# A change to a kernel

A Trainium2 kernel in Tile for eight cores. Each change is traced through the code before it is run; then its result is given, and at the end why.

## The inputs

From the reference program:

~~~python
D_MODEL = 1024
BATCH = 1
SEQ = 1024
DEPTH = 1
DEC_BATCH = 1
DEC_SEQ = 512
PAST_LEN = 128
ATTN_WIDTH = D_MODEL // 2
CONV_WIDTH = D_MODEL - ATTN_WIDTH
HEAD_DIM = 64
N_HEADS = ATTN_WIDTH // HEAD_DIM
N_KV_HEADS = 2
KV_GROUP = N_HEADS // N_KV_HEADS
KV_WIDTH = N_KV_HEADS * HEAD_DIM
IN_WIDTH = ATTN_WIDTH + 2 * KV_WIDTH + 2 * CONV_WIDTH
CONV_K = 31
GRID_W = 64
ROPE_THETA = 10000.0
AXIS_DIM = HEAD_DIM // 2
Q_BLOCK = 128
N_EXPERTS = 16
EXPERT_FF = 2 * D_MODEL
CAPACITY_FACTOR = 2
EPS = 1e-6
kernel_name = "hymba_attn_conformer_ec_moe_encoder"
_drawn_inputs = setup_float32
def setup_float32(seed: int = 0) -> dict:
    key = jax.random.key(0)
    ks = jax.random.split(key, 20)
    f32 = jnp.float32
    def nrm(k, shape, scale):
        return jax.random.normal(k, shape, f32) * scale
    def gain(k, shape):
        return 1.0 + 0.02 * jax.random.normal(k, shape, f32)
    return {
        "x_prompt": nrm(ks[0], (BATCH, SEQ, D_MODEL), 1.0),
        "x_sample": nrm(ks[1], (DEC_BATCH, DEC_SEQ, D_MODEL), 1.0),
        "attn_norm_g": gain(ks[2], (DEPTH, D_MODEL)),
        "w_in": nrm(ks[3], (DEPTH, D_MODEL, IN_WIDTH), D_MODEL ** -0.5),
        "q_norm_g": gain(ks[4], (DEPTH, HEAD_DIM)),
        "k_norm_g": gain(ks[5], (DEPTH, HEAD_DIM)),
        "conv_dw_w": nrm(ks[6], (DEPTH, CONV_K, CONV_WIDTH), CONV_K ** -0.5),
        "conv_dw_b": nrm(ks[7], (DEPTH, CONV_WIDTH), 0.02),
        "conv_ln_g": gain(ks[8], (DEPTH, CONV_WIDTH)),
        "conv_ln_b": nrm(ks[9], (DEPTH, CONV_WIDTH), 0.02),
        "attn_out_g": gain(ks[10], (DEPTH, ATTN_WIDTH)),
        "conv_out_g": gain(ks[11], (DEPTH, CONV_WIDTH)),
        "w_out": nrm(ks[12], (DEPTH, D_MODEL, D_MODEL), D_MODEL ** -0.5),
        "ffn_norm_g": gain(ks[13], (DEPTH, D_MODEL)),
        "w_router": nrm(ks[14], (DEPTH, D_MODEL, N_EXPERTS), D_MODEL ** -0.5),
        "w_gate": nrm(ks[15], (DEPTH, N_EXPERTS, D_MODEL, EXPERT_FF), D_MODEL ** -0.5),
        "w_up": nrm(ks[16], (DEPTH, N_EXPERTS, D_MODEL, EXPERT_FF), D_MODEL ** -0.5),
        "w_down": nrm(ks[17], (DEPTH, N_EXPERTS, EXPERT_FF, D_MODEL), EXPERT_FF ** -0.5),
    }
def setup_float32(seed=0):
    import zlib
    import numpy as np
    out = dict(_drawn_inputs(seed))
    spreads = {}
    factors = {'q_norm_g': 4.269,
     'k_norm_g': 3.853,
     'conv_ln_g': 4.043,
     'conv_ln_b': 4.695,
     'attn_out_g': 4.389,
     'conv_out_g': 4.23,
     'ffn_norm_g': 4.272}
    for name, (base, spread) in spreads.items():
        noise = np.random.default_rng([zlib.crc32(name.encode()), seed]).standard_normal(out[name].shape)
        drawn = base * np.exp(spread * noise) if base else spread * noise
        out[name] = __import__('jax').numpy.asarray(drawn.astype(out[name].dtype))
    for name, factor in factors.items():
        out[name] = (out[name] * factor).astype(out[name].dtype)
    return out
def setup_inputs():
    return {k: jnp.asarray(v).astype(jnp.bfloat16) for k, v in setup_float32(0).items()}
~~~

## The kernel

This version passes the check below. Parts that the changes do not touch are left out, as marked.

~~~python
import contextlib
import numpy as np
import concourse.bass as bass
import concourse.tile as tile
from concourse import mybir
F32 = mybir.dt.float32
BF = mybir.dt.bfloat16
FP = mybir.dt.float16
ACT = mybir.ActivationFunctionType
ALU = mybir.AluOpType
AX = mybir.AxisListType
ET = mybir.EngineType
GRP = [list(range(8))]
EPS = 1e-6
# ... lines 15 to 22 left out
def _rope_table():
    n = 1024
    row = np.repeat(np.arange(n // 64, dtype=np.float64), 64)
    col = np.tile(np.arange(64, dtype=np.float64), n // 64)
    inv = 10000.0 ** (-np.arange(0, 32, 2, dtype=np.float64) / 32)
    ang = np.concatenate([row[:, None] * inv, col[:, None] * inv], axis=-1)
# ... lines 29 to 66 left out
def kernel(tc, ins, outs):
    nc = tc.nc
    pe, dve, act, pool, sp = nc.tensor, nc.vector, nc.scalar, nc.gpsimd, nc.sync
    pid = sp.partition_id()
    xp, xs = ins["x_prompt"][0], ins["x_sample"][0]
# ... lines 72 to 76 left out
    with contextlib.ExitStack() as st:
        RG = st.enter_context(tc.tile_pool(name="RG", bufs=1))
# ... lines 79 to 81 left out
        ps = st.enter_context(tc.tile_pool(name="ps", bufs=8, space=bass.MemoryType.PSUM))
        dr = st.enter_context(tc.tile_pool(name="dr", bufs=1, space=bass.MemoryType.DRAM))
        st.enter_context(tc.manual_schedule(engines={ET.PE, ET.SP}))
        def R(shape, dt, name, kb):
            return RG.tile(shape, dt, name=name, offset=int(kb * KB))
        def T2(shape, dt, name):
            return f2.tile(shape, dt, name=name, tag="f2")
        def PS(shape, dt, name):
            return ps.tile(shape, dt, name=name, tag="b")
# ... lines 91 to 94 left out
        def rsq(out, ss, scale, eps, cols):
# ... lines 96 to 99 left out
            pool.tensor_scalar(tv, ss, scale, eps, op0=ALU.mult, op1=ALU.add)
            pool.tensor_tensor(out, tv, nhalf[p0:p0 + p, 0:cols], op=ALU.pow)
        x0 = R([128, 1024], BF, "x0", 100)
        xt1 = R([128, 1024], BF, "xt1", 102)
        xS2 = R([128, 1024], BF, "xS2", 104)
        win = ins["w_in"][0].rearrange("(k p) c -> p k c", p=128)
        sp.dma_start(out=x0[:], in_=xp[bass.ds(pid * 128, 128), :])
        c16 = cst.tile([128, 336], FP, name="c16")
        act.dma_start(out=c16[:], in_=c16_t[:, :])
        gx = cst.tile([128, 8], BF, name="gx")
        act.dma_start(out=gx[:], in_=ins["attn_norm_g"][0, :].rearrange("(k p) -> p k", p=128), allow_slow_non_contiguous=True)
        sp.dma_start(out=xt1[0:16, :], in_=xp[bass.ds((pid * 128 + 128) % 1024, 16), :])
        sp.dma_start(out=xt1[16:32, :], in_=xp[bass.ds((pid * 128 + 1008) % 1024, 16), :])
        sp.dma_start(out=xt1[32:48, :], in_=xs[bass.ds((pid * 64 + 496) % 512, 16), :])
        sp.dma_start(out=xt1[48:112, :], in_=xs[bass.ds(pid * 64, 64), :])
        sp.dma_start(out=xt1[112:128, :], in_=xs[bass.ds((pid * 64 + 64) % 512, 16), :])
        wkv = R([128, 8, 256], BF, "wkv", 24)
        sp.dma_start(out=wkv[:], in_=win[:, :, 512:768])
        pcs = cst.tile([128, 264], F32, name="pcs")
        sp.dma_start(out=pcs[:], in_=pc_t[bass.ds(pid, 1), :, :].rearrange("a p c -> (a p) c"))
        wcv = R([128, 8, 512], BF, "wcv", 36)
        wcg = R([128, 8, 512], BF, "wcg", 44)
        wq = R([128, 8, 512], BF, "wq", 28)
        sp.dma_start(out=wq[:], in_=win[:, :, 0:512])
        qkg = cst.tile([128, 2, 64], BF, name="qkg")
        sp.dma_start(out=qkg[:, 0, :], in_=ins["q_norm_g"][0, :].partition_broadcast(128))
        sp.dma_start(out=qkg[:, 1, :], in_=ins["k_norm_g"][0, :].partition_broadcast(128))
        c32 = cst.tile([128, 512], F32, name="c32")
        sp.dma_start(out=c32[:], in_=c32_t[:, :])
        dwr = R([32, 512], BF, "dwr", 148)
        pool.memset(dwr[:], 0.0)
        for h in range(2):
            sp.dma_start(out=wcv[:, :, h * 256:(h + 1) * 256], in_=win[:, :, 768 + h * 256:768 + (h + 1) * 256])
            sp.dma_start(out=wcg[:, :, h * 256:(h + 1) * 256], in_=win[:, :, 1280 + h * 256:1280 + (h + 1) * 256])
        sp.dma_start(out=dwr[0:31, :], in_=ins["conv_dw_w"][0])
        sp.dma_start(out=xS2[0:64, :], in_=xs[bass.ds(pid * 64, 64), :])
        sp.dma_start(out=xS2[64:128, :], in_=xs[bass.ds(pid * 64, 64), :])
        dwb = cst.tile([128, 4], BF, name="dwb")
        sp.dma_start(out=dwb[:], in_=ins["conv_dw_b"][0, :].rearrange("(c p) -> p c", p=128), allow_slow_non_contiguous=True)
        gb = R([128, 4, 512], BF, "gb", 154)
        for i, nm in enumerate(("attn_out_g", "conv_out_g", "conv_ln_g", "conv_ln_b")):
            sp.dma_start(out=gb[:, i, :], in_=ins[nm][0, :].partition_broadcast(128))
        gff = R([128, 1024], BF, "gff", 158)
        sp.dma_start(out=gff[:], in_=ins["ffn_norm_g"][0, :].partition_broadcast(128))
        wr = cst.tile([128, 8, 16], BF, name="wr")
        sp.dma_start(out=wr[:], in_=ins["w_router"][0].rearrange("(k p) e -> p k e", p=128))
        wo = R([128, 8, 1024], BF, "wo", 124)
        sp.dma_start(out=wo[:], in_=ins["w_out"][0].rearrange("(k p) c -> p k c", p=128))
        io = cst.tile([128, 1024], FP, name="io")
        sp.dma_start(out=io[:], in_=io_t[0:1, :].rearrange("a n -> (a n)").partition_broadcast(128))
# ... lines 150 to 160 left out
        def load_chunk(e, i):
            kind, c = ORDER[i]
            t = R([128, 4096], BF, f"w{kind}{e}{c}", 8 * i)
            if kind == "d":
                v = t[:].rearrange("p (k c) -> p k c", k=16)
                src = ins["w_down"][0, e].rearrange("(k p) c -> p k c", p=128)[:, :, c * 256:(c + 1) * 256]
            else:
                v = t[:].rearrange("p (k c) -> p k c", k=8)
                w = ins["w_gate"] if kind == "g" else ins["w_up"]
                src = w[0, e].rearrange("(k p) c -> p k c", p=128)[:, :, c * 512:(c + 1) * 512]
            sp.dma_start(out=v, in_=src)
            wch[(e, kind, c)] = v
        identb = cst.tile([128, 128], BF, name="identb")
# ... lines 174 to 179 left out
        pts = [PS([128, 4, 256], BF, "pt") for _ in range(2)]
# ... lines 181 to 189 left out
        def x_norm(i, xt):
            junk = T2([128, 1024], BF, "junk")
            act.activation(junk[:], xt[:], ACT.Square, accum_out=xn_ss[:, i:i + 1])
            pool.tensor_scalar(ms[:, i:i + 1], xn_ss[:, i:i + 1], 1.0 / 1024, EPS, op0=ALU.mult, op1=ALU.add)
            pool.tensor_tensor(xn_rs[:, i:i + 1], ms[:, i:i + 1], nhalf[:, 0:1], op=ALU.pow)
            if i != 1:
                dve.tensor_scalar(eq[:, 0, i:i + 1], ms[:, i:i + 1], 64 * EPS, None, op0=ALU.mult)
                dve.tensor_scalar(eq[:, 1, i:i + 1], ms[:, i:i + 1], EPS, None, op0=ALU.mult)
# ... lines 198 to 200 left out
        for s in range(2):
# ... lines 202 to 211 left out
            rt.append(t)
        def rope(src, rows, nh, j, s, out, rs):
            T = rows.stop - rows.start
# ... lines 215 to 222 left out
            s2 = r3.rearrange("p h (d two) -> p h d two", two=2)
            b2 = rt[s][rows, j, 1, :].rearrange("p (d two) -> p d two", two=2)
            for o, eng in ((0, pool if nh > 2 else dve), (1, dve)):
                eng.tensor_tensor(v2[:, :, :, o], s2[:, :, :, 1 - o],
                                  b2[:, :, o].unsqueeze(1).to_broadcast([T, nh, 32]), op=ALU.mult)
            dve.tensor_tensor(t1[rows], t1[rows], t2[rows], op=ALU.add)
            dve.tensor_tensor(out, t1[rows], rs.unsqueeze(2).to_broadcast([T, nh, 64]), op=ALU.mult)
        KA, KB_, VA, qA, qB = [None] * 2, [None] * 2, [None] * 2, [None] * 2, [None] * 2
# ... lines 231 to 235 left out
        VA[0] = R([128, 8, 2, 129], FP, "VA0", AT + 12)
        VA[1] = R([128, 4, 2, 129], FP, "VA1", AT + 16.25)
# ... lines 238 to 243 left out
        pkP = PS([128, 256], F32, "pk")
        n = 0
        for hl in range(2):
            for k in range(8):
                pe.matmul(pkP[:], lhsT=xT[:, k, hl, 0:128], rhs=wkv[:, k, :], start=n == 0, stop=n == 15)
# ... lines 249 to 252 left out
        pR = PS([128, 256], F32, "pR")
# ... lines 254 to 278 left out
        def k_transpose(s, kh, kl, T):
            pka = PS([128, 2, T], FP, "pka")
            pkb = PS([64, 2, T], FP, "pkb")
# ... lines 282 to 290 left out
        CW = ((0, 160, 128), (160, 96, 64))
        conv_pc = {}
        def conv_proj(s, c):
            lo, w, _ = CW[s]
            pc = PS([128, 2, 256], F32, "pc")
            for j, wt in enumerate((wcv, wcg)):
                n = 0
                for hl in range(2):
                    for k in range(8):
                        pe.matmul(pc[:, j, 0:w], lhsT=wt[:, k, c * 128:(c + 1) * 128], rhs=xT[:, k, hl, lo:lo + w],
# ... lines 301 to 304 left out
        ud = [dr.tile([512, 320], FP, name="ud0"), dr.tile([512, 192], FP, name="ud1")]
        USH = [R([128, 16, 316], FP, "USH0", 52), R([128, 16, 188], FP, "USH1", 52 + 10112 / 1024)]
        def glu(s, c, late=False):
            lo, w, _ = CW[s]
# ... lines 309 to 316 left out
            dve.scalar_tensor_tensor(u[:], th[:], 1.0, cr[:], op0=ALU.add, op1=ALU.mult)
# ... lines 318 to 322 left out
        def shift(s, c):
            sp.dma_start(out=ud[s][c * 128:(c + 1) * 128], in_=Uhl[s][:, c].rearrange("p a t -> p (a t)"))
            n = 2 * CW[s][1] - 4
            src = ud[s][c * 128:(c + 1) * 128].rearrange("(g c) x -> c g x", c=32)
            for j in range(4):
                sp.dma_start(out=USH[s][32 * j:32 * j + 32, 4 * c:4 * c + 4, :], in_=src[:, :, j + 1:j + 1 + n])
        khP, klP, vsP = k_side(0, pkP[:, 0:128], pkP[:, 128:256], slice(0, 128), 128, 0)
        pqP = PS([128, 512], F32, "pq")
        n = 0
        for hl in range(2):
            for k in range(8):
                pe.matmul(pqP[:], lhsT=xT[:, k, hl, 0:128], rhs=wq[:, k, :], start=n == 0, stop=n == 15)
# ... lines 335 to 337 left out
        with tc.collective(replica_groups=GRP, shared_outs=[KA[0][:], KB_[0][0:64], VA[0][:]], sems=2, stream="kp") as cc:
# ... lines 339 to 341 left out
            i3 = cc.remote_dma_broadcast_einops(VA[0][:].rearrange("p r h d -> p r (h d)"), vsP[:].rearrange("p h d -> p (h d)"),
                                                remote_sem=r2, repeat="R p f -> S p R f")
            cc.wait_inc(r1, i1 + i2, acquire=[KA[0][:], KB_[0][0:64]])
            cc.wait_inc(r2, i3, acquire=[VA[0][:]])
        def q_side(s, src, nh, rsi):
# ... lines 347 to 349 left out
            dve.tensor_reduce(ss[:, 0:nh], sq[:].rearrange("p (h d) -> p h d", d=64), axis=AX.X, op=ALU.add)
# ... lines 351 to 367 left out
        load_chunk(0, 0)
        conv_proj(0, 2)
        glu(0, 2)
        pdw = PS([128, 16, 8], F32, "pdw")
# ... lines 372 to 382 left out
        pqa = PS([128, 8, 128], FP, "pqa")
# ... lines 384 to 390 left out
        load_chunk(0, 1)
        load_chunk(0, 2)
        pkS = PS([128, 128], F32, "pk")
        n = 0
        for hl in range(2):
            for k in range(8):
                for v in range(2):
                    pe.matmul(pkS[64 * v:64 * v + 64, :], lhsT=xT[:, k, hl, 176:240], rhs=wkv[:, k, v * 128:(v + 1) * 128],
                              start=n == 0, stop=n == 15)
                n += 1
        pqS = PS([128, 256], F32, "pq")
        n = 0
        for hl in range(2):
            for k in range(8):
                for v in range(2):
                    pe.matmul(pqS[64 * v:64 * v + 64, :], lhsT=xT[:, k, hl, 176:240], rhs=wq[:, k, v * 256:(v + 1) * 256],
# ... lines 407 to 411 left out
        load_chunk(0, 3)
        Vd = dr.tile([512, 258], FP, name="Vd")
        def kq_s():
            kaS, kbS = k_transpose(1, khS, klS, 64)
            with tc.collective(replica_groups=GRP, shared_outs=[KA[1][:], KB_[1][0:64], Vd[:]], sems=2, stream="ks") as cc:
                r1, r2 = cc.sems
                i1 = cc.remote_dma_broadcast_einops(KA[1][:], kaS[:], remote_sem=r1, repeat="R p h t -> S p h R t")
                i2 = cc.remote_dma_broadcast_einops(KB_[1][0:64], kbS[:], remote_sem=r1, repeat="R p h t -> S p h R t")
                i3 = cc.remote_dma_broadcast_einops(Vd[:], vsS[64:128].rearrange("p h d -> p (h d)"),
# ... lines 421 to 427 stand in the diff
            dve.tensor_copy(qA[1][:], pqb[:].rearrange("p i g t -> p g i t"))
            act.copy(qB[1][0:64, 0], pqb[0:64, :, 0, :])
            act.copy(qB[1][0:64, 1], pqb[64:128, :, 1, :])
        Kf = [KA[s][:].rearrange("p h r t -> p h (r t)") for s in range(2)]
        Lf = [KB_[s][:].rearrange("p h r t -> p h (r t)") for s in range(2)]
        mx = cst.tile([128, 2, 8], F32, name="mx")
        dwbf = cst.tile([128, 4], F32, name="dwbf")
        dve.tensor_copy(dwbf[:], dwb[:])
        CV = [R([128, 4, 128], F32, "CV0", 120), R([128, 4, 64], F32, "CV1", 122)]
        def pass1(i):
            for b in range(2):
                for g in range(2):
                    h = g * 4 + i
                    pm = PS([128, 512], F32, "pm")
# ... lines 442 to 444 left out
        def conv(s, c):
            _, w, T = CW[s]
            po = PS([128, 128], F32, "po")
            n = 0
            for tg in range(8):
                for hl in range(2):
                    for gg in range(4):
                        g = 4 * c + gg
                        o = hl * w + 4 * tg
                        pe.matmul(po[32 * gg:32 * gg + 32, 0:T], lhsT=Wd[:, tg, g, :], rhs=USH[s][:, g, o:o + T],
                                  start=n == 0, stop=n == 15)
                    n += 1
            act.activation(CV[s][:, c, :], po[:, 0:T], ACT.Identity, bias=dwbf[:, c:c + 1], scale=0.5)
        for i in range(4):
            pass1(i)
# ... lines 460 to 465 stand in the diff
        PTs = R([128, 4, 2, 256], FP, "PTs", 116)
        nm = S([128, 8], "nm", FP)
        dve.tensor_tensor(nm[:], mx[:, 0], mx[:, 1], op=ALU.max)
        def max_rows(g):
            pn = PS([128, 128], FP, "pn")
            pe.transpose(pn[64:68, :], nm[:, g * 4:(g + 1) * 4], ident, tile_position=(0, 64))
            dve.tensor_tensor(qB[0][64:68, g * 4:(g + 1) * 4, :], pn[64:68, :].unsqueeze(1).to_broadcast([4, 4, 128]),
                              pcs[64:68, 1:5].unsqueeze(2).to_broadcast([4, 4, 128]), op=ALU.mult)
        def scores(g, r):
            p = PS([128, 512], F32, "pst")
            pe.matmul(p[:], lhsT=Kf[0][:, g, r * 128:(r + 1) * 128],
                      rhs=qA[0][:, g * 4:(g + 1) * 4, :].rearrange("p h t -> p (h t)"), start=True, stop=False)
            pe.matmul(p[:], lhsT=Lf[0][0:68, g, r * 128:(r + 1) * 128],
                      rhs=qB[0][0:68, g * 4:(g + 1) * 4, :].rearrange("p h t -> p (h t)"), start=False, stop=True)
            act.activation(PT[g][:, r, :], p[:], ACT.Exp)
        pov = [None, None]
        def pv(g, r):
            if r == 0:
                pov[g] = PS([128, 4, 65], F32, "pov")
            for h in range(4):
                for hl in range(2):
                    w = 65 if hl == 0 else 64
                    pe.matmul(pov[g][:, h, 0:w], lhsT=PT[g][:, r, h * 128:(h + 1) * 128],
                              rhs=VA[0][:, r, g, 65 * hl:65 * hl + w],
                              start=(r == 0 and h == 0 and hl == 0), stop=(r == 7 and h == 3 and hl == 1), skip_group_check=True)
        at = [T2([128, 512], F32, "at") for _ in range(2)]
        def att_out(g):
            rc = S([128, 4], "rc")
            dve.reciprocal(rc[:], pov[g][:, :, 64])
            dve.tensor_tensor(at[0][:, g * 256:(g + 1) * 256].rearrange("p (h d) -> p h d", d=64),
                              pov[g][:, :, 0:64], rc[:].unsqueeze(2).to_broadcast([128, 4, 64]), op=ALU.mult)
        mxs = cst.tile([128, 2, 2], FP, name="mxs")
        def pass1_s():
            for ip in range(2):
                for g in range(2):
                    pm = PS([128, 512], F32, "pm")
                    rows = slice(64 * g, 64 * g + 64)
                    pe.matmul(pm[:], lhsT=qA[1][rows, g, 2 * ip:2 * ip + 2, :].rearrange("p i t -> p (i t)"),
                              rhs=Kf[1][rows, g, :], start=True, stop=True)
                    dve.reduce_max(mxs[:, g, ip:ip + 1], pm[:], axis=AX.X)
        def max_rows_s(g):
            pn = PS([128, 128], FP, "pn")
            pe.transpose(pn[64:66, :], mxs[:, g, :], ident, tile_position=(0, 64))
            dve.tensor_tensor(qB[1][64:66, g].rearrange("p (a b) t -> p a (b t)", a=2), pn[64:66, :].unsqueeze(1).to_broadcast([2, 2, 128]),
                              pcs[64:66, 5:7].unsqueeze(2).to_broadcast([2, 2, 128]), op=ALU.mult)
        def scores_s(g, r):
            p = PS([128, 256], F32, "pst")
            pe.matmul(p[:], lhsT=Kf[1][:, g, r * 128:(r + 1) * 128], rhs=qA[1][:, g].rearrange("p i t -> p (i t)"),
                      start=True, stop=False)
            pe.matmul(p[:], lhsT=Lf[1][0:66, g, r * 128:(r + 1) * 128], rhs=qB[1][0:66, g].rearrange("p i t -> p (i t)"),
                      start=False, stop=True)
            act.activation(PTs[:, r, g, :], p[:], ACT.Exp)
        povs = [None, None]
        def pv_s(g):
            povs[g] = PS([128, 2, 65], F32, "pov")
            n = 0
            for r in range(4):
                for ip in range(2):
                    for hl in range(2):
                        w = 65 if hl == 0 else 64
                        pe.matmul(povs[g][:, ip, 0:w], lhsT=PTs[:, r, g, ip * 128:(ip + 1) * 128],
                                  rhs=VA[1][:, r, g, 65 * hl:65 * hl + w], start=n == 0, stop=n == 15, skip_group_check=True)
                        n += 1
            rc = S([128, 2], "rc")
            dve.reciprocal(rc[:], povs[g][:, :, 64])
            for i2 in range(2):
                rows = slice(64 * i2, 64 * i2 + 64)
                o = at[1][0:64, g * 256:(g + 1) * 256].rearrange("p (a b d) -> p a b d", a=2, b=2)[:, :, i2, :]
                dve.tensor_tensor(o, povs[g][rows, :, 0:64], rc[rows].unsqueeze(2).to_broadcast([64, 2, 64]), op=ALU.mult)
        def conv_post(s):
            T = 128 if s == 0 else 64
            pcv = PS([128, 512], F32, "pcv")
            for c in range(4):
                pe.transpose(pcv[:T, c * 128:(c + 1) * 128], CV[s][:, c, :], identf)
            st6 = S([128, 6], "st6")
            mv = S([128, 2], "mv")
            dve.bn_stats(st6[:T], pcv[:T])
            dve.bn_aggr(mv[:T], st6[:T])
            rl = S([128, 1], "rl")
            rsq(rl[:T], mv[:T, 1:2], 1.0, EPS, 1)
            z = T2([128, 512], F32, "z")
            dve.scalar_tensor_tensor(z[:T], pcv[:T], mv[:T, 0:1], gb[:T, 2, :], op0=ALU.subtract, op1=ALU.mult)
            dve.scalar_tensor_tensor(z[:T], z[:T], rl[:T], gb[:T, 3, :], op0=ALU.mult, op1=ALU.add)
            tz = T2([128, 512], F32, "tz")
            act.activation(tz[:T], z[:T], ACT.Tanh, scale=0.5)
            dve.scalar_tensor_tensor(z[:T], tz[:T], 1.0, z[:T], op0=ALU.add, op1=ALU.mult)
            return z
        def split_norm(s, v, gi, eps):
            T = 128 if s == 0 else 64
            ss = S([128, 1], "ss")
            junk = T2([128, 512], BF, "junk")
            act.activation(junk[:T], v[:T], ACT.Square, accum_out=ss[:T])
            rs = S([128, 1], "rs")
            rsq(rs[:T], ss[:T], 1.0 / 512, eps, 1)
            eng = dve if s == 0 else pool
            if s == 0:
                dve.scalar_tensor_tensor(v[:T], v[:T], rs[:T], gb[:T, gi, :], op0=ALU.mult, op1=ALU.mult)
            else:
                act.activation(v[:T], v[:T], ACT.Copy, scale=rs[:T])
                pool.tensor_tensor(v[:T], v[:T], gb[:T, gi, :], op=ALU.mult)
            o = T2([128, 2, 512], FP, "hl")
            act.copy(o[:T, 0], v[:T])
            eng.tensor_tensor(o[:T, 1], v[:T], o[:T, 0], op=ALU.subtract)
            return o
        mT = [R([128, 16, 128], FP, "mT0", 76), R([128, 16, 64], FP, "mT1", 152)]
        def mix_T(s, o, j):
            T = 128 if s == 0 else 64
            pa = PS([128, 8, T], FP, "pa")
            for hl in range(2):
# ... lines 575 to 624 stand in the diff
            for _ in range(n):
                next(g, None)
        def drain(g):
            for _ in g:
                pass
        rl, rsc = {}, {}
        SQ = ((1024, 128, 8), (512, 64, 4))
        def rank_load(e, s):
            n, cap, nt = SQ[s]
# ... lines 634 to 640 stand in the diff
                sp.dma_start(out=rsc[s][:, 0:nt], in_=rowd[s][2].rearrange("r t -> (r t)").rearrange("(j p) -> p j", p=128),
                             allow_slow_non_contiguous=True)
            return row, col
        def router(s):
            T = 128 if s == 0 else 64
            x1 = X1[s]
            W = 1024 if s == 0 else 512
            pf = T2([128, 512], F32, "pf")
            hh = [T2([128, 2, 512], FP, "hh") for _ in range(W // 512)]
            ss = S([128, 2], "ss2")
            hT = [T2([128, 8, T], FP, "hT") for _ in range(2)]
            nb = W // 512
            pfs = [pf] + [T2([128, 512], F32, "pf") for _ in range(nb - 1)]
            gv = []
            for b in range(nb):
# ... lines 656 to 661 left out
                act.copy(hh[b][:, 0], pfs[b][:])
                dve.tensor_tensor(hh[b][:, 1], pfs[b][:], hh[b][:, 0], op=ALU.subtract)
            junk = T2([128, 1024], BF, "junk")
            act.activation(junk[:, 0:W], x1[:], ACT.Square, accum_out=ss[:, 0:1])
            if s == 1:
                pp = PS([128, 1], F32, "pp")
# ... lines 668 to 670 left out
            rsq(rs[:], ss[:, (0 if s == 0 else 1):(1 if s == 0 else 2)], 1.0 / 1024, EPS, 1)
            for hl in range(2):
                ph = PS([128, 8, T], FP, "ph")
                if s == 0:
                    for k in range(8):
                        pe.transpose(ph[:, k, :], hh[k // 4][:, hl, (k % 4) * 128:(k % 4 + 1) * 128], ident)
                    (act.copy if hl == 0 else dve.tensor_copy)(hT[hl][:], ph[:])
                else:
                    for k in range(4):
                        pe.transpose(ph[:, 2 * k:2 * k + 2, :].rearrange("p a t -> p (a t)"), hh[0][:, hl, k * 128:(k + 1) * 128], ident)
                    (act.copy if hl == 0 else dve.tensor_copy)(
                        hT[hl][:].rearrange("p (a k) t -> p a k t", a=2), ph[:].rearrange("p (k a) t -> p a k t", a=2))
            yield
            with tc.collective(replica_groups=GRP, shared_outs=[hd[s][:]], sems=1, stream=f"h{s}") as cc:
                (r,) = cc.sems
                inc = 0
                for b in range(2):
                    src = hh[b][:, 0, :] if s == 0 else hh[0][64 * b:64 * b + 64, 0, :]
# ... lines 689 to 691 left out
            pl = PS([128, 16], F32, "pl")
            n = 0
            for hl in range(2):
                for k in range(8):
                    pe.matmul(pl[:T], lhsT=hT[hl][:, k, :], rhs=wr[:, k, :], start=n == 0, stop=n == 15)
# ... lines 697 to 710 left out
            paf = PS([24, T], F32, "paf")
            pe.transpose(paf[:], af[:T], identf[:T, :T])
            aT = S([24, 128], "aT")
            dve.tensor_copy(aT[:, 0:T], paf[:])
            with tc.collective(replica_groups=GRP, shared_outs=[rowd[s][:]], sems=1, stream=f"aff{s}") as cc:
                (r,) = cc.sems
                inc = cc.remote_dma_broadcast_einops(rowd[s][:], aT[:, 0:T], remote_sem=r, rearrange="R (S a) t -> S a R t")
                cc.wait_inc(r, inc, acquire=[rowd[s][:]])
            yield
# ... lines 720 to 740 stand in the diff
                    for k in range(4):
                        for v in range(2):
                            pe.matmul(pmS[64 * v:64 * v + 64, :], lhsT=mT[1][:, kk + hl * 4 + k, :],
                                      rhs=wo[:, wk + k, v * 512:(v + 1) * 512], start=n == 0, stop=n == 15)
                        n += 1
                yield
            for v in range(2):
                rows = slice(64 * v, 64 * v + 64)
                dve.tensor_tensor(X1[1][rows], pmS[rows], xrS[rows], op=ALU.add)
            yield from router(1)
        L = cst.tile([128, 6], F32, name="L")
        LA = cst.tile([128, 8, 6], F32, name="LA")
        xg = [[R([128, 8, 128], FP, "xgP0", 96), R([128, 8, 64], FP, "xgS0", 146)],
# ... lines 754 to 760 stand in the diff
            tg = S([128, 8, 3], "tg", FP)
            dve.tensor_copy(tg[:, 0:nt, 0], tokid[:, 0:nt])
            prk = PS([128, 8], F32, "prk")
            wins = S([128, 8], "wins")
            for i in range(nt):
                C = T2([128, n], FP, "C")
                dve.scalar_tensor_tensor(C[:, i * 128:(i + 1) * 128], row[:, i * 128:(i + 1) * 128], col[:, i:i + 1], tri,
                                         op0=ALU.subtract, op1=ALU.is_lt)
                if i < nt - 1:
                    dve.tensor_scalar(C[:, (i + 1) * 128:n], row[:, (i + 1) * 128:n], col[:, i:i + 1], None, op0=ALU.is_le)
# ... lines 771 to 778 left out
            dve.tensor_tensor(rk[:, 0:nt - 1], rk[:, 0:nt - 1], prk[:, 0:nt - 1], op=ALU.add)
# ... lines 780 to 786 left out
            pi = PS([128, 2, 3], F32, "pi")
# ... lines 788 to 802 left out
            pool.indirect_dma_start(out=xr[0:cap, :], out_offset=None, in_=hd[s][:],
                                    in_offset=bass.IndirectOffsetOnAxis(ap=ix[0:cap, 0:1], axis=0))
            xrs[e, s] = xr
            yield
            dve.tensor_scalar(xr[0:cap, :], xr[0:cap, :], rsl[0:cap], None, op0=ALU.mult)
            px = PS([128, 8, cap], FP, "px")
# ... lines 809 to 813 left out
        def gate_up(e, s, hook=lambda m: None):
            cap = SQ[s][1]
            per = 256 // cap
            for m0 in range(0, 16, per):
                pab = PS([128, 2, per, cap], F32, "pab")
                for i in range(per):
                    m = m0 + i
                    for j, kd in enumerate("gu"):
                        w = wch[(e, kd, m // 4)]
                        for k in range(8):
                            pe.matmul(pab[:, j, i, :], lhsT=w[:, k, (m % 4) * 128:(m % 4 + 1) * 128], rhs=xg[e][s][:, k, :],
                                      start=(j == 0 and i == 0 and k == 0), stop=(j == 1 and i == per - 1 and k == 7),
                                      skip_group_check=True)
                    hook(m)
                sl = S([128, per, cap], "sl")
                act.activation(sl[:], pab[:, 0], ACT.Silu)
                dve.tensor_tensor(ac[s][:, m0:m0 + per, :], sl[:], pab[:, 1], op=ALU.mult)
        Rp = [R([128, 2, 8, 64], BF, f"Rp{e}", 148 + 2 * e) for e in range(2)]
        Rs = R([128, 2, 8, 64], BF, "Rs", 152)
        def down_p(e, hook=lambda m: None):
            Op = T2([128, 2, 8, 64], BF, "Op")
            for a in range(2):
                py = PS([128, 512], F32, "py")
                for q in range(2):
                    for k in range(16):
                        pe.matmul(py[:, q * 256:(q + 1) * 256], lhsT=ac[0][:, k, :], rhs=wch[(e, "d", 2 * a + q)][:, k, :],
                                  start=(q == 0 and k == 0), stop=(q == 1 and k == 15), skip_group_check=True)
                    hook(2 * a + q)
                f = py[:].rearrange("p (s f) -> p s f", s=8)
# ... lines 843 to 849 left out
        def down_s(e):
            rs_ = Rs[64 * e:64 * e + 64]
            for a in range(2):
                Os = T2([64, 8, 64], BF, "Os")
                py = PS([128, 256], F32, "pys")
                for k in range(16):
                    for v in range(2):
                        pe.matmul(py[64 * v:64 * v + 64, :], lhsT=ac[1][:, k, :], rhs=wch[(e, "d", 2 * a + v)][:, k, :],
                                  start=k == 0, stop=k == 15)
                act.copy(Os[:, 0:4], py[0:64, :].rearrange("p (s f) -> p s f", s=4))
                dve.tensor_copy(Os[:, 4:8], py[64:128, :].rearrange("p (s f) -> p s f", s=4))
                with tc.collective(replica_groups=GRP, shared_outs=[rs_[:, a]], sems=1, stream="down") as cc:
# ... lines 862 to 898 stand in the diff
            (r,) = cc.sems
            inc = 0
            for a in range(2):
                inc += cc.remote_dma_broadcast_einops(XDp[:, :, a, :], X1[0][:, a * 512:(a + 1) * 512].rearrange("p (s f) -> p s f", s=8),
                                                      remote_sem=r, rearrange="R p S f -> S p R f")
# ... lines 904 to 915 stand in the diff
            (r,) = cc.sems
            inc = cc.remote_dma_broadcast_einops(LA[:], L[:], remote_sem=r, repeat="R p f -> S p R f")
            cc.wait_inc(r, inc, acquire=[LA[:]])
        Gp = [R([128, 8, 1024], FP, "Gp0", 100), R([128, 8, 1024], FP, "Gp1", 124)]
        Gs = R([128, 8, 512], FP, "Gs", 116)
        accP = [PS([128, 4, 2, 64], F32, f"acc{i}") for i in range(2)]
        accS = PS([128, 4, 2, 64], F32, "accS")
# ... lines 923 to 931 left out
        def combine_s(a):
            for t in range(4):
                for r in range(8):
                    pe.matmul(accS[:, t, a], lhsT=Gs[:, r, t * 128:(t + 1) * 128], rhs=Rs[:, a, r, :],
                              start=(a == 0 and t == 0 and r == 0), stop=(a == 1 and t == 3 and r == 7), skip_group_check=True)
        ya = [R([128, 8, 8, 64], BF, "ya0", 100), R([128, 8, 8, 64], BF, "ya1", 108)]
        yas = [R([128, 4, 8, 64], BF, "yas0", 0), R([128, 4, 8, 64], BF, "yas1", 4)]
        def out_p(a):
            yb = T2([128, 8, 64], BF, "yb")
            for b in range(2):
                dve.tensor_tensor(yb[:, 4 * b:4 * b + 4], accP[b][:, :, a, :], XDp[:, 4 * b:4 * b + 4, a, :], op=ALU.add)
# ... lines 943 to 946 left out
            sp.dma_start(out=outs[0][0].rearrange("(t p) c -> p t c", p=128)[:, :, a * 512:(a + 1) * 512],
                         in_=ya[a][:].rearrange("p t r f -> p t (r f)"))
        def out_s(a):
            ys = T2([128, 4, 64], BF, "ys")
            dve.tensor_tensor(ys[:], accS[:, :, a, :], xds[:, :, a, :], op=ALU.add)
# ... lines 952 to 955 left out
            sp.dma_start(out=outs[1][0].rearrange("(t p) c -> p t c", p=128)[:, :, a * 512:(a + 1) * 512],
                         in_=yas[a][:].rearrange("p t r f -> p t (r f)"))
        xds = T2([128, 4, 2, 64], F32, "xds")
        sp.dma_start(out=xds[:], in_=xd1[:].rearrange("(t p) v f -> p t v f", p=128))
# ... lines 960 to 964 left out
                gmat(Gs, 512, 4, m - 8)
        gate_up(1, 0, gm)
        combine_p(0, slice(0, 2))
        drain(down_p(1))
        combine_p(1, slice(0, 1))
        out_p(0)
        def half_b(m):
# ... lines 972 to 978 stand in the diff
            combine_s(a)
            out_s(a)
~~~

## The check

Each version is built for the chip and then run in the instruction-level simulator with its race detector on. The run must end, and the outputs must be finite and agree with the reference within bounds. A version can fail by a data race, a semaphore race, a deadlock, NaN or inf, wrong values, a read of memory that it has not written, or a refusal by the build. The simulator fills memory that was never written with NaN and refuses most reads of bytes that still belong to an earlier tile. Tile gives a tile its slot at its first write; tiles of one tag take their slots in the order in which the code first writes them, while other ready work may be reordered; a deadlock over slots is found when the kernel is built. The race detector takes semaphore waits and drains, with what follows from them, as order. Queue order serves between TensorE's matmuls and transposes, except in the row-tile case below; on another engine it does not order a compute instruction's write after an earlier compute instruction's read, whatever the distance. It also counts as data races, when nothing orders them, two engines on one PSUM bank and 32-partition quadrant, reads included; two matmuls from different row tiles of one tiling mode into one bank and quadrant; and two Pool instructions in which different Q7 cores both read or both write the same 16 partitions, the cores being counted from each operand's start partition. A wait on an engine's compute instruction covers its earlier compute instructions. Most reads of SBUF or PSUM bytes last written under another tensor's name are refused, padding included.

## Change 1, to the kernel above

~~~diff
--- before.py
+++ after.py
@@ -421,7 +421,6 @@
                                                     remote_sem=r2, repeat="R p f -> S (R p) f")
                 cc.wait_inc(r1, i1 + i2, acquire=[KA[1][:], KB_[1][0:64]])
                 cc.wait_inc(r2, i3, acquire=[Vd[:]])
-            sp.dma_start(out=VA[1][:].rearrange("p j h d -> p j (h d)"), in_=Vd[:].rearrange("(j p) f -> p j f", p=128))
             pqb = PS([128, 4, 2, 64], FP, "pqb")
             for h in range(4):
                 pe.transpose(pqb[:, h].rearrange("p g t -> p (g t)"), qhS[:, h].rearrange("p a d -> p (a d)"), ident)
@@ -460,6 +459,13 @@
             conv_proj(1, i)
             conv(0, i)
             glu(1, i)
+            if i == 1:
+                kq_s()
+        sp.dma_start(out=VA[1][:].rearrange("p j h d -> p j (h d)"), in_=Vd[:].rearrange("(j p) f -> p j f", p=128))
+        xrP = R([128, 1024], BF, "xrP", 82)
+        xrS = R([128, 512], BF, "xrS", 123)
+        for v in range(2):
+            sp.dma_start(out=xrS[64 * v:64 * v + 64, :], in_=xs[bass.ds(pid * 64, 64), v * 512:(v + 1) * 512])
         for i in range(4, 7):
             load_chunk(0, i)
         PT = [R([128, 8, 512], FP, f"PT{g}", 100 + 8 * g) for g in range(2)]
@@ -575,50 +581,6 @@
                 for k in range(4):
                     pe.transpose(pa[:, hl * 4 + k, :], o[:T, hl, k * 128:(k + 1) * 128], ident[:T, :T])
             (act.copy if j == 0 or s == 1 else dve.tensor_copy)(mT[s][:, 8 * j:8 * j + 8, :], pa[:])
-        cz = [conv_post(0), None]
-        kq_s()
-        max_rows(0)
-        for r in range(8):
-            scores(0, r)
-        max_rows(1)
-        co0 = split_norm(0, cz[0], 1, 4 * EPS)
-        for r in range(8):
-            scores(1, r)
-            pv(0, r)
-        att_out(0)
-        mix_T(0, co0, 1)
-        for r in range(8):
-            pv(1, r)
-        att_out(1)
-        ao0 = split_norm(0, at[0], 0, EPS)
-        pass1_s()
-        for c in range(4):
-            conv(1, c)
-        xrP = R([128, 1024], BF, "xrP", 82)
-        xrS = R([128, 512], BF, "xrS", 84)
-        sp.dma_start(out=xrP[:], in_=xp[bass.ds(pid * 128, 128), :])
-        for v in range(2):
-            sp.dma_start(out=xrS[64 * v:64 * v + 64, :], in_=xs[bass.ds(pid * 64, 64), v * 512:(v + 1) * 512])
-        X1 = [R([128, 1024], F32, "X1p", 112), R([128, 512], F32, "X1s", 152)]
-        pmP = [PS([128, 512], F32, "pmP") for _ in range(2)]
-        n = 0
-        for hh in range(2):
-            for hl in range(2):
-                for k in range(4):
-                    pe.matmul(pmP[hh][:], lhsT=mT[0][:, 8 + hl * 4 + k, :], rhs=wo[:, 4 + k, hh * 512:(hh + 1) * 512],
-                              start=(hl == 0 and k == 0), stop=False)
-        mix_T(0, ao0, 0)
-        for hh in range(2):
-            for hl in range(2):
-                for k in range(4):
-                    pe.matmul(pmP[hh][:], lhsT=mT[0][:, hl * 4 + k, :], rhs=wo[:, k, hh * 512:(hh + 1) * 512],
-                              start=False, stop=(hl == 1 and k == 3))
-            dve.tensor_tensor(X1[0][:, hh * 512:(hh + 1) * 512], pmP[hh][:], xrP[:, hh * 512:(hh + 1) * 512], op=ALU.add)
-        max_rows_s(0)
-        max_rows_s(1)
-        for g in range(2):
-            for r in range(4):
-                scores_s(g, r)
         rowd = [dr.tile([3, 8, 128], F32, name="rd0"), dr.tile([3, 8, 64], F32, name="rd1")]
         hd = [dr.tile([1024, 1024], FP, name="hd0"), dr.tile([512, 1024], FP, name="hd1")]
         def step(g, n=1):
@@ -634,7 +596,7 @@
             col = S([128, 8], "col")
             flat = rowd[s][e].rearrange("r t -> (r t)")
             sp.dma_start(out=col[:, 0:nt], in_=flat.rearrange("(j p) -> p j", p=128), allow_slow_non_contiguous=True)
-            row = R([128, n], F32, f"row{e}{s}", 100 + 4 * e if s == 0 else 108 + 2 * e)
+            row = R([128, n], F32, f"row{e}{s}", 100 + 4 * e if s == 0 else 116 + 2 * e)
             sp.dma_start(out=row[:], in_=flat.partition_broadcast(128))
             if e == 0:
                 rsc[s] = S([128, 8], "rsc")
@@ -720,21 +682,12 @@
             for e in range(2):
                 rl[e, s] = rank_load(e, s)
             yield
-        load_chunk(0, 7)
-        load_chunk(0, 8)
-        r0 = router(0)
-        next(r0)
-        pv_s(0)
-        pv_s(1)
-        next(r0)
-        cz[1] = conv_post(1)
-        next(r0)
         def sample_2():
+            co1 = split_norm(1, cz[1], 1, 4 * EPS)
             ao1 = split_norm(1, at[1], 0, EPS)
-            co1 = split_norm(1, cz[1], 1, 4 * EPS)
             pmS = PS([128, 512], F32, "pmS")
             n = 0
-            for o, kk, wk in ((ao1, 0, 0), (co1, 8, 4)):
+            for o, kk, wk in ((co1, 8, 4), (ao1, 0, 0)):
                 mix_T(1, o, kk // 8)
                 yield
                 for hl in range(2):
@@ -754,7 +707,7 @@
               [R([128, 8, 128], FP, "xgP1", 98), R([128, 8, 64], FP, "xgS1", 147)]]
         ac = [R([128, 16, 128], BF, "acP", 140), R([128, 16, 64], BF, "acS", 144)]
         xrs = {}
-        mk = dr.tile([128, 8], FP, name="mk")
+        mk = dr.tile([64, 8], FP, name="mk")
         def rank(e, s, rc):
             n, cap, nt = SQ[s]
             row, col = rc
@@ -862,37 +815,92 @@
                     (r,) = cc.sems
                     inc = cc.remote_dma_broadcast_einops(rs_[:, a], Os[:], remote_sem=r, rearrange="R p S f -> S p R f")
                     cc.wait_inc(r, inc, acquire=[rs_[:, a]])
+        X1 = [R([128, 1024], F32, "X1p", 112), R([128, 512], F32, "X1s", 152)]
+        cz = [None, None]
+        max_rows(0)
+        for r in range(3):
+            scores(0, r)
+        pass1_s()
+        for r in range(3, 6):
+            scores(0, r)
+        max_rows_s(0)
+        max_rows_s(1)
+        for g in range(2):
+            for r in range(4):
+                scores_s(g, r)
+        for r in range(6, 8):
+            scores(0, r)
+        for c in range(4):
+            conv(1, c)
+        for i in range(7, 9):
+            load_chunk(0, i)
+        cz[1] = conv_post(1)
+        pv_s(0)
+        pv_s(1)
+        max_rows(1)
         s2 = sample_2()
+        for r in range(8):
+            scores(1, r)
+            pv(0, r)
+            if r in (1, 3, 5, 6):
+                step(s2)
+        load_chunk(0, 9)
+        att_out(0)
+        cz[0] = conv_post(0)
+        co0 = split_norm(0, cz[0], 1, 4 * EPS)
+        for r in range(8):
+            pv(1, r)
+        att_out(1)
+        ao0 = split_norm(0, at[0], 0, EPS)
         step(s2)
+        mix_T(0, co0, 1)
+        sp.dma_start(out=xrP[:], in_=xp[bass.ds(pid * 128, 128), :])
+        pmP = [PS([128, 512], F32, "pmP") for _ in range(2)]
+        n = 0
+        for hh in range(2):
+            for hl in range(2):
+                for k in range(4):
+                    pe.matmul(pmP[hh][:], lhsT=mT[0][:, 8 + hl * 4 + k, :], rhs=wo[:, 4 + k, hh * 512:(hh + 1) * 512],
+                              start=(hl == 0 and k == 0), stop=False)
+        step(s2)
+        mix_T(0, ao0, 0)
+        for hh in range(2):
+            for hl in range(2):
+                for k in range(4):
+                    pe.matmul(pmP[hh][:], lhsT=mT[0][:, hl * 4 + k, :], rhs=wo[:, k, hh * 512:(hh + 1) * 512],
+                              start=False, stop=(hl == 1 and k == 3))
+            dve.tensor_tensor(X1[0][:, hh * 512:(hh + 1) * 512], pmP[hh][:], xrP[:, hh * 512:(hh + 1) * 512], op=ALU.add)
+        r0 = router(0)
+        step(s2)
+        next(r0)
+        step(s2)
+        rank01 = rank(0, 1, rl[0, 1])
+        next(r0)
+        step(rank01, 4)
+        next(r0)
+        step(rank01, 2)
+        sp.dma_start(out=mk[:], in_=xrs[0, 1][0:64, 0:8])
+        for i in range(10, 12):
+            load_chunk(0, i)
+        step(rank01)
         drain(r0)
         rank00 = rank(0, 0, rl[0, 0])
+        gate_up(0, 1, lambda m: step(rank00) if m >= 8 else None)
+        step(rank00, 2)
+        down_s(0)
+        drain(rank00)
         r10 = rank(1, 0, rl[1, 0])
-        step(s2)
-        step(rank00, 8)
-        step(s2)
-        step(rank00, 2)
-        step(s2)
-        step(r10, 4)
-        drain(rank00)
-        sp.dma_start(out=mk[:], in_=xrs[0, 0][:, 0:8])
-        for i in range(9, 12):
-            load_chunk(0, i)
+        r11 = rank(1, 1, rl[1, 1])
         def bg(m):
             if m in (1, 2):
                 step(r10, 2)
-            if m in (3, 4, 6):
+            if m in (3, 4, 5, 6, 7, 9):
                 step(r10)
-            if m in (0, 3, 4, 8):
-                step(s2)
-            if m == 8:
-                rl01.append(rank(0, 1, rl[0, 1]))
-            if m > 8:
-                step(rl01[0])
-        rl01 = []
+            if m > 9:
+                step(r11)
         gate_up(0, 0, bg)
         drain(r10)
-        drain(s2)
-        drain(rl01[0])
+        drain(r11)
         XDp = R([128, 8, 2, 64], F32, "XDp", 154)
         xd1 = dr.tile([512, 2, 64], F32, name="xd1")
         with tc.collective(replica_groups=GRP, shared_outs=[XDp[:], xd1[:]], sems=1, stream="res") as cc:
@@ -904,12 +912,9 @@
                 inc += cc.remote_dma_broadcast_einops(xd1[:, a, :], X1[1][64 * a:64 * a + 64].rearrange("p (s f) -> p s f", s=8),
                                                       remote_sem=r, rearrange="R p S f -> S (R p) f")
             cc.wait_inc(r, inc, acquire=[XDp[:], xd1[:]])
-        r11 = rank(1, 1, rl[1, 1])
-        gate_up(0, 1, lambda m: step(r11, 1 if m % 2 and m < 13 else 0))
         for i in range(8):
             load_chunk(1, i)
         drain(down_p(0))
-        down_s(0)
         for i in range(8, 12):
             load_chunk(1, i)
         with tc.collective(replica_groups=GRP, shared_outs=[LA[:]], sems=1, stream="lists") as cc:
@@ -972,7 +977,6 @@
             if m == 7:
                 combine_p(1, slice(1, 2))
                 out_p(1)
-        drain(r11)
         gate_up(1, 1, half_b)
         down_s(1)
         for a in range(2):
~~~

### Trace

1. Hunks in the diff's order.
- `kq_s` loses the `VA[1]` load from `Vd`.
- The pass-1 loop calls `kq_s()` at i == 1. The `VA[1]` load follows the loop. `xrP` (82 KB) and `xrS` (now 123 KB) are made there, and `xrS` is loaded.
- The old schedule after `mix_T` is removed. The sample row tiles move from 108 + 2e to 116 + 2e.
- In `sample_2`, co1 comes before ao1. `mk` becomes 64 rows.
- The new schedule stands after `down_s`. Chunks 7 and 8 load after `conv(1,c)`, chunk 9 loads after the `scores(1,r)`/`pv(0,r)` loop, and chunks 10 and 11 load after part of rank01. `gate_up(0,1)` and `down_s(0)` move ahead of `gate_up(0,0)` and ahead of the "res" collective.
- The later `drain(r11)`, `gate_up(0,1)` and `down_s(0)` go.

2. Vd and VA1. Who orders the read of `Vd`? The collective in `kq_s` ends with `cc.wait_inc(r2, i3, acquire=[Vd[:]])`, and `kq_s()` runs at i == 1. The SP load comes after i == 3, and its first reader, `pv_s`, comes later still. The order write, acquire, load, read is kept.

3. `xrS` at 123 KB. The size is 512 × 2 = 1024 B, so it covers 123 to 124. CV1 is 4 × 64 × 4 = 1024 B at 122 to 123, and `wo` begins at 124. The three touch but do not overlap. Gs (116 to 124) is much later. The place of `Wd` is left out, so nothing is concluded about it.

4. Row tiles at 116 and 118. Each is 512 × 4 = 2 KB, together 116 to 120, the place of PTs (4 × 2 × 256 × 2 = 4 KB). PTs is last read in `pv_s(0)` and `pv_s(1)`. The rows are written by `rank_load(e,1)` at the end of `router(1)`, many PE instructions later. The wait on PTs can be met.

5. Generator counts. `sample_2` yields four times in its loop: co1 transposes, co1 matmuls, ao1 transposes, ao1 matmuls. The steps at r = 1, 3, 5, 6 use those four. Step 5 does the X1[1] add and reaches router(1)'s first printed yield, step 6 a left-out one, step 7 the yield after the affinity collective, and step 8 `rank_load` for s = 1. Step 8 is the one after `next(r0)`. Then `rank(0, 1, rl[0, 1])` finds its key, as far as the printed yields show. Some lines of `router` and `rank` are left out, so the exact place of `xrs[0, 1]` among six steps is not settled here.

6. Chunk addresses. `load_chunk` makes `R([128, 4096], BF, ..., 8 * i)`, which is 8192 B. Chunk 7 is 56 to 64 and chunk 8 is 64 to 72. USH0 is 52 to 61.875 and USH1 is 61.875 to 67.75. Both chunks are loaded after `conv(1,c)`, the last printed reader of USH1, and USH0 was last read in the pass-1 loop. These two waits can be met.

7. Chunk 9 is 72 to 80. What else lives there? `mT = [R([128, 16, 128], FP, "mT0", 76), ...]` is 16 × 128 × 2 = 4096 B, so 76 to 80. The upper half of chunk 9 is exactly mT0. Before the change, `for i in range(9, 12)` ran after all matmuls that read `mT[0]`. Now `load_chunk(0, 9)` stands straight after the r loop, while mT0 is first written later, in `mix_T(0, co0, 1)` by `dve.tensor_copy(mT[s][:, 8:16, :], pa[:])`.

8. Which of the two takes the bytes first? SP is in `manual_schedule`, so its DMAs go in code order: chunks 7, 8, 9, then `xrP`. No SP work in the four s2 steps stands between chunks 8 and 9. The mT0 write needs `pa`, whose transposes need `co0` and stand in PE's fixed order after the whole `pv(0,r)` loop. In code and in time chunk 9 is written first.

9. When does chunk 9 let go? Its readers are `gate_up(0,1)`/`gate_up(0,0)` if its kind is g or u, or `down_s(0)`/`down_p(0)` if d. All are PE matmuls. PE is also in fixed order, and before any of them it must issue `pe.matmul(pmP[hh][:], lhsT=mT[0][:, 8 + hl * 4 + k, :], ...)`. Those matmuls need the mT0 copy, the copy needs bytes 76 to 80 KB, and these come free only after the later PE matmuls. The cycle is: mT0 write, chunk 9 release, gate or down matmuls, pmP matmuls, mT0 write. No free reordering on ACT, DVE or Pool breaks it, since the closing edge is PE's own order.

10. Could the opposite order save it, with mT0 written first and chunk 9 waiting? SP would then hold chunk 9 until the pmP matmuls, while `xrP`, behind it on SP, is only needed by the X1 add. That order has no cycle, but it is not what the code writes. `load_chunk(0, 9)` precedes `mix_T(0, co0, 1)`, so the copy is the later claimant.

11. Chunks 10 (80 to 88) and 11 (88 to 96). `xrP` at 82 to 84 is read in the X1[0] adds, which stand before `for i in range(10, 12)`. That order is sound.

12. A second overlap: X1s is 512 × 4 = 2 KB at 152 to 154, and Rs is 2 × 8 × 64 × 2 = 2 KB at 152 to 154. `down_s(0)` now writes Rs through its collective before the "res" collective reads `X1[1][64 * a:64 * a + 64]`. Before the change, res came first. Rs must now wait for a reader that the code places later. PE need not stop there at once, and whether the res send may pass the down send depends on the order of collectives, which the printed lines do not settle. It is a possible further deadlock.

13. Weighing. Step 9 gives a cycle that stands on every schedule with PE and SP in code order. It is a slot cycle, so the build would meet it before any simulated value. Step 12 is of the same kind but less certain and later. The forecast is a deadlock over 76 to 80 KB between chunk 9 and mT0.

Verdict before the run: it deadlocks (chance of passing: 4 in 100).

### Result

The version deadlocked.

~~~text
concourse.bass_interp.DeadlockException: Deadlock detected!
Tile Rs_1361 (needed by I-2799, InstRemoteDMABroadcastHostgenTriggerAnt from kernel.py::814) is waiting for a slot of tag 'offset=155648 bytes=2048 bufs=1 align_bytes=32' of pool 'RG' (bufs=1); all of that tag's slots are held by X1s_1363.
Tile mT0_1344 (needed by I-2110, InstTensorCopy from kernel.py::583) is waiting for a slot of tag 'offset=77824 bytes=4096 bufs=1 align_bytes=32' of pool 'RG' (bufs=1); live tiles on the bytes of that tag's free slots: wd01_1955.
If the tiles on a line above must be live at the same time, raise bufs= for their tag or give some of them another tag.
If tiles on the same bytes must be live at the same time, give one of them other bytes, for example with offset= or a larger ring window.
Core 0, ins I-2114, InstMatmult from kernel.py::863 deadlocked waiting for instruction I-2110, InstTensorCopy from kernel.py::583 to complete in instruction I-2114
Core 0, ins I-2115, InstMatmult from kernel.py::863 deadlocked waiting for instruction I-2110, InstTensorCopy from kernel.py::583 to complete in instruction I-2115
Core 0, ins I-2115, InstMatmult from kernel.py::863 deadlocked waiting for instruction I-2114, InstMatmult from kernel.py::863 to start in instruction I-2115
Core 0, ins I-2116, InstMatmult from kernel.py::863 deadlocked waiting for instruction I-2115, InstMatmult from kernel.py::863 to start in instruction I-2116
Core 0, ins I-2119, InstMatmult from kernel.py::863 deadlocked waiting for instruction I-2110, Ins
~~~

## Trying a fix

Step 9 found the cycle: I-2110 needs mT0 (offset 77824), held by wd01, chunk 9. Step 12 found the Rs line: I-2799 needs offset 155648, held by X1s. Chunk 9 must follow the last mT0 matmul, and "res" must precede `down_s(0)`. The message's tail is cut.

~~~diff
--- before.py
+++ after.py
@@ -845,5 +845,4 @@
             if r in (1, 3, 5, 6):
                 step(s2)
-        load_chunk(0, 9)
         att_out(0)
         cz[0] = conv_post(0)
@@ -871,4 +870,5 @@
                               start=False, stop=(hl == 1 and k == 3))
             dve.tensor_tensor(X1[0][:, hh * 512:(hh + 1) * 512], pmP[hh][:], xrP[:, hh * 512:(hh + 1) * 512], op=ALU.add)
+        load_chunk(0, 9)
         r0 = router(0)
         step(s2)
@@ -888,4 +888,15 @@
         gate_up(0, 1, lambda m: step(rank00) if m >= 8 else None)
         step(rank00, 2)
+        XDp = R([128, 8, 2, 64], F32, "XDp", 154)
+        xd1 = dr.tile([512, 2, 64], F32, name="xd1")
+        with tc.collective(replica_groups=GRP, shared_outs=[XDp[:], xd1[:]], sems=1, stream="res") as cc:
+            (r,) = cc.sems
+            inc = 0
+            for a in range(2):
+                inc += cc.remote_dma_broadcast_einops(XDp[:, :, a, :], X1[0][:, a * 512:(a + 1) * 512].rearrange("p (s f) -> p s f", s=8),
+                                                      remote_sem=r, rearrange="R p S f -> S p R f")
+                inc += cc.remote_dma_broadcast_einops(xd1[:, a, :], X1[1][64 * a:64 * a + 64].rearrange("p (s f) -> p s f", s=8),
+                                                      remote_sem=r, rearrange="R p S f -> S (R p) f")
+            cc.wait_inc(r, inc, acquire=[XDp[:], xd1[:]])
         down_s(0)
         drain(rank00)
@@ -902,15 +913,4 @@
         drain(r10)
         drain(r11)
-        XDp = R([128, 8, 2, 64], F32, "XDp", 154)
-        xd1 = dr.tile([512, 2, 64], F32, name="xd1")
-        with tc.collective(replica_groups=GRP, shared_outs=[XDp[:], xd1[:]], sems=1, stream="res") as cc:
-            (r,) = cc.sems
-            inc = 0
-            for a in range(2):
-                inc += cc.remote_dma_broadcast_einops(XDp[:, :, a, :], X1[0][:, a * 512:(a + 1) * 512].rearrange("p (s f) -> p s f", s=8),
-                                                      remote_sem=r, rearrange="R p S f -> S p R f")
-                inc += cc.remote_dma_broadcast_einops(xd1[:, a, :], X1[1][64 * a:64 * a + 64].rearrange("p (s f) -> p s f", s=8),
-                                                      remote_sem=r, rearrange="R p S f -> S (R p) f")
-            cc.wait_inc(r, inc, acquire=[XDp[:], xd1[:]])
         for i in range(8):
             load_chunk(1, i)
~~~

Chunk 9 now waits only for earlier PE matmuls, and the last printed reader of X1s precedes the first write of Rs. XDp takes 154 to 158 KB sooner, but the printed readers of `gb` there have already passed. Chunks 10 and 11 keep their place behind chunk 9 on SP. The risk is a fault hidden by the deadlock: a wait in the f2 ring, whose size is not printed, or a race in the reordered parts. A pass is somewhat more likely than not. Chance of passing: 64 in 100.

The patched version passed the check.

The run confirms the two moves together; the patched version was not run on a chip. The patch cures the slot cycle and gives up the early load of chunk 9 straight after the `scores(1, r)`/`pv(0, r)` loop. "Must follow" and "must precede" are too strong: other bytes for `mT0` or `Rs` would serve. "Waits only for earlier PE matmuls" rests on unprinted users of 72 to 76 KB. Neither move was tested alone.

## Why change 1 failed

Of two tiles placed on the same bytes, the one written later in program order waits for the last use of the earlier one. Here the `mT0` copy waited for the down matmuls that read chunk 9, and these stand in PE's order behind the `pmP` matmuls that need the copy. Before change 1, `for i in range(9, 12)` stood after the last `mT[0]` matmul, and "res" stood before `down_s(0)`. Whether `Rs` behind `X1s` would deadlock alone was not run: the `X1[1]` sends of "res" stand beside `X1[0]` sends that were stuck behind `mT0`.

On a chip. The build stops while the instructions are being ordered, so no program exists and nothing reaches a chip.

The trace in hindsight. The forecast was right. Step 9 decided it, resting on steps 7 and 8. The result settles that chunk 9 has kind d, which step 9 left open, so its readers are the down matmuls. The overlap in step 12 shows in the message as a blocked slot; a cycle of its own remains possible, not shown, since the patched version made both moves at once. Step 5 rested on left-out lines of `router` and `rank` and said so; step 3 left the place of `Wd` open, and the runs do not settle it.

To carry over. When a change moves the first write of a fixed-offset tile ahead of that of another tile on its bytes, list every tile on those bytes and check that no reader of the moved tile stands, by its data or by an engine's code order, behind work that needs a tile still to be written there.
